# A change to a kernel

A Trainium2 kernel in Tile. Each change is traced through the code before it is run; then its result is given, and at the end why.

## The inputs

From the reference program:

~~~python
D_MODEL = 1024
BATCH = 1
SEQ = 2048
DEPTH = 1
HEAD_DIM = 64
MIX_WIDTH = D_MODEL
FOX_HEADS = (MIX_WIDTH // 2) // HEAD_DIM
SWA_Q_HEADS = (MIX_WIDTH // 2) // HEAD_DIM
SWA_KV_HEADS = 2
SWA_GROUP = SWA_Q_HEADS // SWA_KV_HEADS
WINDOW = 128
Q_BLOCK = 128
ROPE_THETA = 10000.0
RMS_EPS = 1e-6
FOX_W = FOX_HEADS * HEAD_DIM
SWA_W = SWA_Q_HEADS * HEAD_DIM
SWA_KV_W = SWA_KV_HEADS * HEAD_DIM
IN_SIZES = (FOX_W, FOX_W, FOX_W, FOX_HEADS, FOX_W, SWA_W, SWA_KV_W, SWA_KV_W, SWA_W)
IN_WIDTH = FOX_W * 4 + FOX_HEADS + SWA_W * 2 + SWA_KV_W * 2
kernel_name = "hybrid_fox_swa_sink_parallel_heads"
_drawn_inputs = setup_inputs
def setup_inputs(seed: int = 0) -> dict:
    key = jax.random.key(seed)
    ks = jax.random.split(key, 12)
    x = jax.random.normal(ks[0], (BATCH, SEQ, D_MODEL), jnp.float32)
    c = jax.random.normal(ks[1], (BATCH, D_MODEL), jnp.float32)
    positions = jnp.broadcast_to(jnp.arange(SEQ, dtype=jnp.int32)[None, :], (BATCH, SEQ))
    w_ada = jax.random.normal(ks[2], (DEPTH, D_MODEL, 3 * D_MODEL), jnp.float32) * (0.5 * D_MODEL ** -0.5)
    b_ada = jax.random.normal(ks[3], (DEPTH, 3 * D_MODEL), jnp.float32) * 0.02
    g_pre = 1.0 + 0.1 * jax.random.normal(ks[4], (DEPTH, D_MODEL), jnp.float32)
    w_in = jax.random.normal(ks[5], (DEPTH, D_MODEL, IN_WIDTH), jnp.float32) * D_MODEL ** -0.5
    b_fgate = jax.random.uniform(ks[6], (DEPTH, FOX_HEADS), jnp.float32, 1.0, 4.0)
    sinks = jax.random.normal(ks[7], (DEPTH, SWA_Q_HEADS), jnp.float32)
    w_out = jax.random.normal(ks[8], (DEPTH, MIX_WIDTH, D_MODEL), jnp.float32) * MIX_WIDTH ** -0.5
    g_post = 1.0 + 0.1 * jax.random.normal(ks[9], (DEPTH, D_MODEL), jnp.float32)
    return {"x": x, "c": c, "positions": positions, "w_ada": w_ada, "b_ada": b_ada,
            "g_pre": g_pre, "w_in": w_in, "b_fgate": b_fgate, "sinks": sinks,
            "w_out": w_out, "g_post": g_post}
def setup_inputs(seed=0):
    import zlib
    import numpy as np
    out = dict(_drawn_inputs(seed))
    spreads = {}
    factors = {'sinks': 8.0}
    for name, (base, spread) in spreads.items():
        noise = np.random.default_rng([zlib.crc32(name.encode()), seed]).standard_normal(out[name].shape)
        drawn = base * np.exp(spread * noise) if base else spread * noise
        out[name] = __import__('jax').numpy.asarray(drawn.astype(out[name].dtype))
    for name, factor in factors.items():
        out[name] = (out[name] * factor).astype(out[name].dtype)
    return out
~~~

## The kernel

This version passes the check below. Parts that the changes do not touch are left out, as marked.

~~~python
import math
from contextlib import ExitStack
import concourse.bass as bass
import concourse.tile as tile
from concourse import mybir
from concourse.bass_isa import ReduceOp
from concourse.masks import make_identity
from concourse._compat import with_exitstack
F32 = mybir.dt.float32
F32R = mybir.dt.float32r
F16 = mybir.dt.float16
BF16 = mybir.dt.bfloat16
I32 = mybir.dt.int32
AF = mybir.ActivationFunctionType
ALU = mybir.AluOpType
AX = mybir.AxisListType
P = 128
S = 2048
D = 1024
KT = D // P
NB = S // P
CH = 512
NCH = S // CH
HALF = 1024
EPS = 1e-6
PS_SCALE = 2.0 ** -25
NEG = -1.0e30
W_AHEAD = 400
EVAC_AHEAD = 1000
ROPE_AHEAD = 300
LIFT = 10.0 * math.log(2.0)
TWO_PI = 2.0 * math.pi
OFF_QA, OFF_KA, OFF_VA, OFF_FA, OFF_ZA = 0, 512, 1024, 1536, 1544
OFF_QB, OFF_KB, OFF_VB, OFF_ZB = 2056, 2568, 2696, 2824
@with_exitstack
def hybrid_layer(
    ctx: ExitStack,
    tc: tile.TileContext,
    x: bass.AP,
# ... lines 40 to 51 left out
):
    nc = tc.nc
    V, A, G, PE, SP = nc.vector, nc.scalar, nc.gpsimd, nc.tensor, nc.sync
    xs, os_ = x[0], out[0]
    w_ada0, w_in0, w_out0 = w_ada[0], w_in[0], w_out[0]
    DRAM = bass.MemoryType.DRAM
    PSUM = bass.MemoryType.PSUM
    dram = ctx.enter_context(tc.tile_pool(name="dram", bufs=1, space=DRAM))
    ps_s = ctx.enter_context(tc.tile_pool(name="ps_s", bufs=2, space=PSUM))
    ps_mm = ctx.enter_context(tc.tile_pool(name="ps_mm", bufs=2, space=PSUM))
    ps_pv = ctx.enter_context(tc.tile_pool(name="ps_pv", bufs=2, space=PSUM))
    const = ctx.enter_context(tc.tile_pool(name="const", bufs=1))
    small = ctx.enter_context(tc.tile_pool(name="small", bufs=4))
    o_d = [dram.tile([P, D], F32, name=f"o_d{t}") for t in range(NB)]
    z_d = dram.tile([KT, P, S], F32, name="z_d")
    cum_d = dram.tile([P, P], F32, name="cum_d")
    gg_d = dram.tile([P, D], F32, name="gg_d")
    def sm(n, tag):
        return small.tile([P, n], F32, tag=tag, name=tag)
    def pow2_floor(dst, src, bits_tag):
        t = sm(1, bits_tag)
        V.tensor_scalar(t[:], src, 1.0e-30, None, op0=ALU.max)
        V.tensor_scalar(dst.bitcast(I32), t[:].bitcast(I32), 0x7F800000, None, op0=ALU.bitwise_and)
    def rsqrt_mean(dst, ss, n):
        v = sm(n, "rs_v")
        V.tensor_scalar(v[:], ss, 1.0 / D, EPS, op0=ALU.mult, op1=ALU.add)
        y = sm(n, "rs_y")
        h = small.tile([P, n], I32, tag="rs_h", name="rs_h")
# ... lines 80 to 89 left out
    right = ExitStack()
    hpool = right.enter_context(tc.tile_pool(name="hpool", bufs=1, side="right"))
    wpool = right.enter_context(tc.tile_pool(name="wpool", bufs=2, side="right"))
    swx = ExitStack()
    swc = swx.enter_context(tc.tile_pool(name="swc", bufs=1, side="right"))
    hT = [hpool.tile([P, 2, KT, CH], F16, name=f"hT{i}") for i in range(NCH)]
    cosT = swc.tile([P, S], F32, name="cosT")
    sinT = swc.tile([P, S], F32, name="sinT")
    pH = const.tile([P, 1], F32, name="pH")
    Gp = const.tile([P, KT], F32, name="Gp")
    Shp = const.tile([P, KT], F32, name="Shp")
    def load_w(pieces, name, width=P):
        raw = wpool.tile([P, KT, width], F32, tag=f"wraw{width}", name=f"wr_{name}")
        o = 0
        for col0, n in pieces:
            SP.dma_start(raw[:, :, o:o + n], w_in0[:, col0:col0 + n].rearrange("(k p) n -> p k n", p=P))
            o += n
        with tc.high_priority(offset=W_AHEAD):
            mx = sm(1, "w_mx")
            V.tensor_reduce(mx[:], raw[:], axis=AX.XY, op=ALU.max, apply_absolute_value=True)
            mx2 = sm(1, "w_mx2")
            G.partition_all_reduce(mx2[:], mx[:], channels=P, reduce_op=ReduceOp.max)
            pw = sm(1, "w_pw")
            pow2_floor(pw[:], mx2[:], "w_p2")
            sw = sm(1, "w_sw")
            V.reciprocal(sw[:], pw[:])
            V.tensor_scalar(sw[:], sw[:], 2.0 ** 14, None, op0=ALU.mult)
            whl = wpool.tile([P, 2, KT, width], F16, tag=f"whl{width}", name=f"wh_{name}")
            A.activation(whl[:, 0], raw[:], AF.Identity, scale=sw[:])
            V.scalar_tensor_tensor(whl[:, 1], raw[:], sw[:], whl[:, 0], op0=ALU.mult, op1=ALU.subtract)
        return whl, pw
    def kappa(pw, name):
        kap = const.tile([P, 1], F32, name=f"kap_{name}")
        V.tensor_scalar(kap[:], pw[:], pH[:], 0.125, op0=ALU.mult, op1=ALU.mult)
        return kap
    ident = const.tile([P, P], F32, name="ident")
    identb = const.tile([P, P], BF16, name="identb")
    dmask = const.tile([P, P], BF16, name="dmask")
    bmask = const.tile([P, 2 * P], F32, name="bmask")
    bfg = const.tile([P, 8], F32, name="bfg")
    snk = const.tile([P, 8], F32, name="snk")
    with tc.tile_pool(name="start", bufs=1) as st, tc.tile_pool(name="xin", bufs=7) as xin, \
            tc.tile_pool(name="hst", bufs=3) as hst, tc.tile_pool(name="wad", bufs=2) as wad:
        rows = st.tile([P, P], F32, name="rows")
# ... lines 134 to 138 left out
        def load_x(t):
            xt[t] = xin.tile([P, D], F32, tag="xt", name=f"xt{t}")
            SP.dma_start(xt[t][:], xs[t * P:(t + 1) * P, :])
        for t in range(4):
            load_x(t)
        make_identity(nc, ident)
        V.tensor_copy(identb[:], ident[:])
        ones = st.tile([P, P], F32, name="ones")
        V.memset(ones[:], 1.0)
        pt = ps_mm.tile([P, CH], F32, tag="mm", name="pt")
        PE.transpose(pt[:, :P], rows[:], ident[:])
        cols = st.tile([P, 40], F32, name="cols")
        V.tensor_copy(cols[:], pt[:, :40])
        th = st.tile([P, KT], F32, name="th")
        A.activation(th[:], cols[:, 0:8], AF.Tanh, scale=0.5)
        hc = st.tile([P, KT], F32, name="hc")
        V.tensor_scalar(hc[:], cols[:, 0:8], 0.5, None, op0=ALU.mult)
        sil = st.tile([P, KT], F32, name="sil")
        V.scalar_tensor_tensor(sil[:], th[:], 1.0, hc[:], op0=ALU.add, op1=ALU.mult)
        acc = st.tile([P, 2 * D], F32, name="acc")
        for k in range(KT):
            wa = wad.tile([P, 2 * D], F32, tag="wa", name=f"wa{k}")
# ... lines 161 to 165 left out
        pm = ps_mm.tile([P, CH], F32, tag="mm", name="pm")
        for j in range(16):
            PE.matmul(pm[:, j:j + 1], acc[:, j * P:(j + 1) * P], ones[:, 0:1], start=True, stop=True)
        mod = st.tile([P, 16], F32, name="mod")
        V.tensor_tensor(mod[:], pm[:, 0:16], cols[:, 16:32], op=ALU.add)
        gcol = st.tile([P, KT], F32, name="gcol")
        V.scalar_tensor_tensor(gcol[:], mod[:, 8:16], 1.0, cols[:, 8:16], op0=ALU.add, op1=ALU.mult)
        absg = st.tile([P, KT], F32, name="absg")
        V.scalar_tensor_tensor(absg[:], gcol[:], -1.0, gcol[:], op0=ALU.mult, op1=ALU.max)
        abss = st.tile([P, KT], F32, name="abss")
        V.scalar_tensor_tensor(abss[:], mod[:, 0:8], -1.0, mod[:, 0:8], op0=ALU.mult, op1=ALU.max)
        bnd = st.tile([P, KT], F32, name="bnd")
        V.scalar_tensor_tensor(bnd[:], absg[:], 32.0, abss[:], op0=ALU.mult, op1=ALU.add)
        bmx = st.tile([P, 1], F32, name="bmx")
        V.tensor_reduce(bmx[:], bnd[:], axis=AX.X, op=ALU.max)
        bmx2 = st.tile([P, 1], F32, name="bmx2")
        G.partition_all_reduce(bmx2[:], bmx[:], channels=P, reduce_op=ReduceOp.max)
        pow2_floor(pH[:], bmx2[:], "p2t")
        ipH = st.tile([P, 1], F32, name="ipH")
        V.reciprocal(ipH[:], pH[:])
        V.tensor_scalar(ipH[:], ipH[:], 2.0 ** 14, None, op0=ALU.mult)
        V.tensor_scalar(Gp[:], gcol[:], ipH[:], None, op0=ALU.mult)
        V.tensor_scalar(Shp[:], mod[:, 0:8], ipH[:], None, op0=ALU.mult)
        early = {}
        for ci in range(NCH):
            ss = sm(4, "ss")
            rst = sm(4, "rst")
            for u in range(4):
                t = ci * 4 + u
                if t >= 4:
                    load_x(t)
                junk = hst.tile([P, D], BF16, tag="junk", name="junk")
# ... lines 198 to 206 left out
            for k2 in range(KT // 2):
                px = ps_s.tile([P, 2, CH], F32, tag="s", name="px")
# ... lines 209 to 212 left out
                for kk in range(2):
                    k = k2 * 2 + kk
                    hf = hst.tile([P, CH], F32, tag="hf", name="hf")
# ... lines 216 to 224 left out
        zero = st.tile([P, 2 * P], F32, name="zero")
        V.memset(zero[:], 0.0)
        bm1 = st.tile([P, 2 * P], F32, name="bm1")
# ... lines 228 to 231 left out
        with tc.high_priority(offset=ROPE_AHEAD):
            posi = st.tile([P, CH], I32, name="posi")
            ifr = st.tile([P, 1], F32, name="ifr")
# ... lines 235 to 237 left out
            ang = st.tile([P, CH], F32, name="ang")
            kh = st.tile([P, CH], F32, name="kh")
            kl = st.tile([P, CH], F32, name="kl")
            V.tensor_copy(ang[:], posi[:])
            V.tensor_scalar(ang[:], ang[:], ifr[:], None, op0=ALU.mult)
            MAGIC = 1.5 * 2.0 ** 23
# ... lines 244 to 258 left out
            PI_IN = 3.1415925
            V.tensor_scalar(ang[:], ang[:], PI_IN, -PI_IN, op0=ALU.min, op1=ALU.max)
            sp_ = st.tile([P, CH], F32, name="sp_")
            sn_ = st.tile([P, CH], F32, name="sn_")
            cs_ = st.tile([P, CH], F32, name="cs_")
# ... lines 264 to 273 left out
        gpb = st.tile([P, D], F32, name="gpb")
        SP.dma_start(gpb[:], g_post[0].partition_broadcast(P))
        bgb = st.tile([P, D], F32, name="bgb")
        SP.dma_start(bgb[:], b_ada[0, 2 * D:3 * D].partition_broadcast(P))
        for k in range(KT):
            wa = wad.tile([P, 2 * D], F32, tag="wa", name=f"wg{k}")
# ... lines 280 to 284 left out
        gg = st.tile([P, D], F32, name="gg")
        for n in range(2):
            pg = ps_mm.tile([P, CH], F32, tag="mm", name="pg")
            PE.matmul(pg[:], ones[:], acc[:, n * CH:(n + 1) * CH], start=True, stop=True)
            V.tensor_tensor(gg[:, n * CH:(n + 1) * CH], pg[:], bgb[:, n * CH:(n + 1) * CH], op=ALU.add)
        V.tensor_tensor(gg[:], gg[:], gpb[:], op=ALU.mult)
        SP.dma_start(gg_d[:], gg[:])
        dm32 = st.tile([P, P], F32, name="dm32")
        G.affine_select(dm32[:], zero[:, :P], [[-1, P]], ALU.is_ge, NEG, base=0, channel_multiplier=1)
        V.tensor_copy(dmask[:], dm32[:])
        triu = st.tile([P, P], F32, name="triu")
        G.affine_select(triu[:], ones[:], [[1, P]], ALU.is_ge, 0.0, base=0, channel_multiplier=-1)
        wf, pwf = load_w([(OFF_FA, 8)], "fa", 8)
        kap_f = kappa(pwf, "fa")
        kf = const.tile([P, 1], F32, name="kf")
        V.tensor_scalar(kf[:], kap_f[:], PS_SCALE, None, op0=ALU.mult)
        pf = ps_mm.tile([P, NB, 2, 8], F32, tag="mm", name="pf")
        for t in range(NB):
            ci, o = t // 4, (t % 4) * P
            for k in range(KT):
                PE.matmul(pf[:, t], hT[ci][:, 0, k, o:o + P], wf[:, :, k, :], start=(k == 0), stop=False)
                PE.matmul(pf[:, t, 0], hT[ci][:, 1, k, o:o + P], wf[:, 0, k, :], start=False, stop=(k == KT - 1))
        fl = st.tile([P, NB, 8], F32, name="fl")
# ... lines 308 to 310 left out
        nf = st.tile([P, NB, 8], F32, name="nf")
        V.tensor_scalar(nf[:], fl[:], -1.0, None, op0=ALU.mult)
        na = st.tile([P, NB, 8], F32, name="na")
# ... lines 314 to 316 left out
        ls = st.tile([P, NB, 8], F32, name="ls")
        V.scalar_tensor_tensor(ls[:], nf[:], 0.0, na[:], op0=ALU.max, op1=ALU.add)
        lsf = ls[:].rearrange("p t h -> p (t h)")
        pc = ps_mm.tile([P, CH], F32, tag="mm", name="pc")
        PE.matmul(pc[:, 0:P], triu[:], lsf, start=True, stop=True)
        PE.matmul(pc[:, P:2 * P], ones[:], lsf, start=True, stop=True)
        cm = st.tile([P, 2, NB, 8], F32, name="cm")
        V.tensor_copy(cm[:].rearrange("p a t h -> p (a t h)"), pc[:, 0:2 * P])
        tot = st.tile([P, 8], F32, name="tot")
        V.memset(tot[:], 0.0)
        cs = st.tile([P, 8, NB], F32, name="cs")
        for t in range(NB):
            V.tensor_tensor(cs[:, :, t], cm[:, 0, t, :], tot[:], op=ALU.add)
            V.tensor_tensor(tot[:], tot[:], cm[:, 1, t, :], op=ALU.add)
        pt2 = ps_mm.tile([P, CH], F32, tag="mm", name="pt2")
        PE.transpose(pt2[:, :P], cs[:].rearrange("p h t -> p (h t)"), ident[:])
        cr = st.tile([P, P], F32, name="cr")
        V.tensor_copy(cr[:], pt2[:, :P])
        SP.dma_start(cum_d[:], cr[:])
    att = ExitStack()
    def att_pool(name, bufs):
        return att.enter_context(tc.tile_pool(name=name, bufs=bufs, reuse_waits="tile"))
    op_ = att_pool("op", 2)
    stp = att_pool("stp", 3)
    abp = att_pool("abp", 4)
    kp = att_pool("kp", 5)
    vp = att_pool("vp", 3)
    php = att_pool("php", 4)
    ptp = att_pool("ptp", 3)
    def project(whl, evac):
        for ci in range(NCH):
            ps = ps_mm.tile([P, CH], F32, tag="mm", name="psmm")
            for k in range(KT):
                for n, (a, b) in enumerate(((0, 0), (0, 1), (1, 0))):
                    PE.matmul(ps[:], whl[:, a, k, :], hT[ci][:, b, k, :],
                              start=(k == 0 and n == 0), stop=(k == KT - 1 and n == 2))
            with tc.high_priority(offset=EVAC_AHEAD):
                evac(ci, ps)
    def split_psum(ps, hi, lo):
        A.activation(hi, ps, AF.Copy, scale=PS_SCALE)
        V.scalar_tensor_tensor(lo, ps, PS_SCALE, hi, op0=ALU.mult, op1=ALU.subtract)
    def stack_q(stg, dst, r0, o):
        c_ = slice(o, o + CH)
        SP.dma_start(dst[0:64, :, c_], stg[r0:r0 + 64, :, :])
        SP.dma_start(dst[64:128, 0, c_], stg[r0:r0 + 64, 1, :])
        SP.dma_start(dst[64:128, 1, c_], stg[r0:r0 + 64, 0, :])
    def stack_k(stg, dst, r0, o):
        SP.dma_start(dst[0:64, o:o + CH], stg[r0:r0 + 64, 0, :])
        SP.dma_start(dst[64:128, o:o + CH], stg[r0:r0 + 64, 1, :])
    def project_v(col0, name):
        whl, pw = early.pop("vb") if name == "vb" else load_w([(col0, P)], name)
        kap = kappa(pw, name)
        tiles = []
        def evac(ci, ps):
            stg = stp.tile([P, 2, CH], F16, tag="st", name="stv")
            split_psum(ps[:], stg[:, 0, :], stg[:, 1, :])
            if ci % 2 == 0:
                tiles.append(vp.tile([P, 2, 2, 4, P], F16, tag="v", name="vt"))
            SP.dma_start_transpose(tiles[-1][:, ci % 2].rearrange("p a b c -> p (a b) c"),
                                   stg[:].rearrange("p a n -> p (a n)"))
        project(whl, evac)
        return tiles, kap
    def v_block(tiles, kb, hl):
        return tiles[kb // 8][:, (kb // 4) % 2, hl, kb % 4, :]
    def project_z(col0, kt, name):
        whl, pw = load_w([(col0, P)], name)
        cz = const.tile([P, 1], F32, name=f"cz_{name}")
        V.tensor_scalar(cz[:], pw[:], pH[:], 2.0 ** -29, op0=ALU.mult, op1=ALU.mult)
        def evac(ci, ps):
            t = op_.tile([P, CH], F32, tag="tz", name="tz")
            A.activation(t[:], ps[:], AF.Tanh, scale=cz[:])
            V.scalar_tensor_tensor(t[:], t[:], 1.0, ps[:], op0=ALU.add, op1=ALU.mult)
            SP.dma_start(z_d[kt, :, ci * CH:(ci + 1) * CH], t[:])
        project(whl, evac)
        return cz
    with tc.tile_pool(name="swt", bufs=2, reuse_waits="tile") as swt, \
            tc.tile_pool(name="sws", bufs=4, reuse_waits="tile") as sws:
        def rope_evac(ci, ps, stg):
            cols_ = slice(ci * CH, (ci + 1) * CH)
            qf = swt.tile([P, CH], F32, tag="qf", name="qf")
            A.activation(qf[:], ps[:], AF.Copy, scale=PS_SCALE)
            qs = swt.tile([P, CH], F32, tag="qs", name="qs")
            for r in range(4):
                SP.dma_start(qs[32 * r:32 * r + 32, :], qf[32 * (r ^ 1):32 * (r ^ 1) + 32, :])
            V.tensor_tensor(qf[:], qf[:], cosT[:, cols_], op=ALU.mult)
            G.tensor_tensor(qs[:], qs[:], sinT[:, cols_], op=ALU.mult)
            V.tensor_tensor(qf[:], qf[:], qs[:], op=ALU.add)
            A.activation(stg[:, 0, :], qf[:], AF.Copy)
            V.tensor_tensor(stg[:, 1, :], qf[:], stg[:, 0, :], op=ALU.subtract)
        wk, pwk = early.pop("kb")
        kap_k = kappa(pwk, "kb")
        kst = [[kp.tile([P, HALF], F16, tag="k", name=f"kb{g}") for g in range(2)] for _ in range(2)]
        def evac_kb(ci, ps):
            stg = stp.tile([P, 2, CH], F16, tag="st", name="stk")
            rope_evac(ci, ps, stg)
            for g in range(2):
                stack_k(stg, kst[ci // 2][g], 64 * g, (ci % 2) * CH)
        project(wk, evac_kb)
        vtl, kap_v = project_v(OFF_VB, "vb")
        for j in range(4):
# ... lines 417 to 419 left out
            def evac_qb(ci, ps):
                stg = stp.tile([P, 2, CH], F16, tag="st", name="stq")
                rope_evac(ci, ps, stg)
                for h in range(2):
                    if ci % 2 == 0:
                        ab[h, ci // 2] = abp.tile([P, 2, HALF], F16, tag="ab", name="ab")
                    stack_q(stg, ab[h, ci // 2], 64 * h, (ci % 2) * CH)
# ... lines 427 to 429 left out
            scl = const.tile([P, 1], F32, name=f"scl_b{j}")
            V.tensor_scalar(scl[:], kap_q[:], kap_k[:], 0.125, op0=ALU.mult, op1=ALU.mult)
            fac = const.tile([P, 1], F32, name=f"fac_b{j}")
            V.tensor_tensor(fac[:], kap_v[:], cz[:], op=ALU.mult)
            for i in range(NB):
# ... lines 435 to 438 left out
                pss = ps_s.tile([P, 2, 2 * P], F32, tag="s", name="pss")
                sm_ = sws.tile([P, 2, 2 * P], F32, tag="ss", name="sm_")
# ... lines 441 to 460 left out
                ph = php.tile([P, 2 * HALF], F16, tag="ph", name="phb")
# ... lines 462 to 471 left out
                ptt = ptp.tile([P, 16, P], F16, tag="pt", name="ptb")
                SP.dma_start_transpose(ptt[:, :4 * nk, :], ph[:, :4 * w])
                po = ps_pv.tile([P, 2, 64], F32, tag="pv", name="pob")
                for h in range(2):
                    for b in range(nk):
                        for n, (pp_, vv) in enumerate(((0, 0), (0, 1), (1, 0))):
                            PE.matmul(po[:, h, :], ptt[:, (pp_ * 2 + h) * nk + b, :],
                                      v_block(vtl, k0 + b, vv)[:, 64 * g:64 * g + 64],
                                      start=(b == 0 and n == 0), stop=(b == nk - 1 and n == 2))
                on = op_.tile([P, P], F32, tag="on", name="on")
                for h in range(2):
                    V.tensor_scalar(on[:, h * 64:(h + 1) * 64], po[:, h, :], rinv[:, h:h + 1], fac[:],
                                    op0=ALU.mult, op1=ALU.mult)
                SP.dma_start(o_d[i][:, (4 + j) * P:(5 + j) * P], on[:])
    swx.close()
    with tc.tile_pool(name="fxc", bufs=2, side="right", reuse_waits="tile") as fxc, \
            tc.tile_pool(name="fxs", bufs=3, side="right", reuse_waits="tile") as fxs:
        vtl = cz = kap_v = None
        for hd in range(8):
            ab, ks = [], []
            def evac_qk(ci, ps):
                stg = stp.tile([P, 2, CH], F16, tag="st", name="stq")
                split_psum(ps[:], stg[:, 0, :], stg[:, 1, :])
                if ci % 2 == 0:
                    ab.append(abp.tile([P, 2, HALF], F16, tag="ab", name="ab"))
                    ks.append(kp.tile([P, HALF], F16, tag="k", name="ka"))
                stack_k(stg, ks[-1], 64, (ci % 2) * CH)
                stack_q(stg, ab[-1], 0, (ci % 2) * CH)
            wqk, pwqk = load_w([(OFF_QA + hd * 64, 64), (OFF_KA + hd * 64, 64)], f"qk{hd}")
            project(wqk, evac_qk)
            kap = kappa(pwqk, f"qk{hd}")
            hh = hd % 2
            if hh == 0:
                vtl, kap_v = project_v(OFF_VA + hd * 64, f"va{hd}")
                cz = project_z(OFF_ZA + hd * 64, hd // 2, f"za{hd}")
                fac = const.tile([P, 1], F32, name=f"fac_a{hd}")
                V.tensor_tensor(fac[:], kap_v[:], cz[:], op=ALU.mult)
            scl = const.tile([P, 1], F32, name=f"scl_a{hd}")
            V.tensor_scalar(scl[:], kap[:], kap[:], 0.125, op0=ALU.mult, op1=ALU.mult)
            isc = const.tile([P, 1], F32, name=f"isc_a{hd}")
            V.reciprocal(isc[:], scl[:])
            nsc = const.tile([P, 1], F32, name=f"nsc_a{hd}")
            V.tensor_scalar(nsc[:], scl[:], -1.0, None, op0=ALU.mult)
            cb = fxc.tile([P, S], F32, tag="cb", name="cb")
            SP.dma_start(cb[:], cum_d[hd * NB:(hd + 1) * NB, :].rearrange("t n -> (t n)").partition_broadcast(P))
            G.tensor_scalar(cb[:], cb[:], isc[:], None, op0=ALU.mult)
            for i in range(NB):
                n_k = (i + 1) * P
                qo = (i % 8) * P
                q = ab[i // 8]
                po = ps_pv.tile([P, 64], F32, tag="pv", name="poa")
                s32 = fxs.tile([P, S], F32, tag="s32", name="s32")
                m = sm(2, "a_m")
                npc = (n_k + HALF - 1) // HALF
                for pc_ in range(npc):
                    lo_k = pc_ * HALF
                    hi_k = min(n_k, lo_k + HALF)
                    pss = ps_s.tile([P, HALF], F32, tag="s", name="psa")
                    for o in range(lo_k, hi_k, CH):
                        e = min(o + CH, hi_k)
                        r = slice(o - lo_k, e - lo_k)
                        PE.matmul(pss[:, r], q[:, 0, qo:qo + P], ks[pc_][:, r], start=True, stop=False)
                        if e == n_k:
                            PE.matmul(pss[:, e - P - lo_k:e - lo_k], identb[:], dmask[:], start=False, stop=False)
                        PE.matmul(pss[:, r], q[:, 1, qo:qo + P], ks[pc_][:, r], start=False, stop=True)
                    V.tensor_tensor_reduce(s32[:, lo_k:hi_k], pss[:, 0:hi_k - lo_k], cb[:, lo_k:hi_k], scale=1.0,
                                           scalar=-3.0e38, op0=ALU.add, op1=ALU.max, accum_out=m[:, pc_:pc_ + 1])
                nb_ = sm(1, "a_nb")
                if npc == 2:
                    V.tensor_tensor(m[:, 0:1], m[:, 0:1], m[:, 1:2], op=ALU.max)
                V.tensor_scalar(nb_[:], m[:, 0:1], nsc[:], LIFT, op0=ALU.mult, op1=ALU.add)
                rs = sm(2, "a_rs")
                for pc_ in range(npc):
                    lo_k = pc_ * HALF
                    hi_k = min(n_k, lo_k + HALF)
                    w = hi_k - lo_k
                    nk = w // P
                    ph = php.tile([P, 2 * HALF], F16, tag="ph", name="pha")
                    A.activation(ph[:, 0:w], s32[:, lo_k:hi_k], AF.Exp, scale=scl[:], bias=nb_[:])
                    A.activation(s32[:, lo_k:hi_k], s32[:, lo_k:hi_k], AF.Exp, scale=scl[:], bias=nb_[:],
                                 accum_out=rs[:, pc_:pc_ + 1])
                    V.tensor_tensor(ph[:, w:2 * w], s32[:, lo_k:hi_k], ph[:, 0:w], op=ALU.subtract)
                    ptt = ptp.tile([P, 16, P], F16, tag="pt", name="pta")
                    SP.dma_start_transpose(ptt[:, :2 * nk, :], ph[:, :2 * w])
                    for b in range(nk):
                        for n, (pp_, vv) in enumerate(((0, 0), (0, 1), (1, 0))):
                            PE.matmul(po[:], ptt[:, pp_ * nk + b, :],
                                      v_block(vtl, pc_ * 8 + b, vv)[:, 64 * hh:64 * hh + 64],
                                      start=(pc_ == 0 and b == 0 and n == 0),
                                      stop=(pc_ == npc - 1 and b == nk - 1 and n == 2))
                if npc == 2:
                    V.tensor_tensor(rs[:, 0:1], rs[:, 0:1], rs[:, 1:2], op=ALU.add)
                rinv = sm(1, "a_ri")
                V.reciprocal(rinv[:], rs[:, 0:1])
                on = op_.tile([P, 64], F32, tag="ona", name="ona")
                V.tensor_scalar(on[:], po[:], rinv[:], fac[:], op0=ALU.mult, op1=ALU.mult)
                SP.dma_start(o_d[i][:, hd * 64:(hd + 1) * 64], on[:])
    right.close()
    att.close()
    def out_pool(name, bufs, side):
        return ctx.enter_context(tc.tile_pool(name=name, bufs=bufs, side=side, reuse_waits="tile"))
    wo = out_pool("wo", 1, "right")
    wor = out_pool("wor", 2, "right")
    oin = out_pool("oin", 2, "left")
    yp = out_pool("yp", 2, "left")
    wohl = wo.tile([P, 2, KT, D], F32R, name="wohl")
    for k in range(KT):
        raw = wor.tile([P, D], F32, tag="raw", name="woraw")
        SP.dma_start(raw[:], w_out0[k * P:(k + 1) * P, :])
        A.activation(wohl[:, 0, k, :], raw[:], AF.Copy)
        V.tensor_tensor(wohl[:, 1, k, :], raw[:], wohl[:, 0, k, :].bitcast(F32), op=ALU.subtract)
    gg = wo.tile([P, D], F32, name="gg2")
    SP.dma_start(gg[:], gg_d[:])
    for t in range(NB):
        rows_ = slice(t * P, (t + 1) * P)
        onat = oin.tile([P, D], F32, tag="onat", name="onat")
        SP.dma_start(onat[:], o_d[t][:])
        zc = oin.tile([P, KT, P], F32, tag="zc", name="zc")
        SP.dma_start(zc[:], z_d[:, :, rows_].rearrange("k p n -> p k n"))
        pot = ps_s.tile([P, KT, P], F32, tag="s", name="pot")
# ... lines 592 to 594 left out
        ohl = oin.tile([P, 2, KT, P], F32R, tag="ohl", name="ohl")
        A.activation(ohl[:, 0], zc[:], AF.Copy)
        V.tensor_tensor(ohl[:, 1], zc[:], ohl[:, 0].bitcast(F32), op=ALU.subtract)
        xr = yp.tile([P, D], F32, tag="xr", name="xr")
        SP.dma_start(xr[:], xs[rows_, :])
        yg = yp.tile([P, D], F32, tag="yg", name="yg")
        ss = sm(2, "y_ss")
        for n in range(2):
            py = ps_mm.tile([P, CH], F32, tag="mm", name="py")
# ... lines 604 to 608 left out
            junk = yp.tile([P, CH], BF16, tag="yj", name="yj")
# ... lines 610 to 616 left out
_INS = ["x", "c", "positions", "w_ada", "b_ada", "g_pre", "w_in", "b_fgate", "sinks", "w_out", "g_post"]
_OUTS = [((1, S, D), "float32")]
def kernel(**inputs):
# ... lines 620 to 626 left out
    for name in _INS:
        a = _np.ascontiguousarray(inputs[name])
        arrays[f"in_{name}_dram"] = a
        args.append(nc.dram_tensor(f"in_{name}_dram", a.shape, _mybir.dt.from_np(a.dtype), kind="ExternalInput").ap())
    freq = _np.array([[10000.0 ** (-(j % 32) / 32.0)] for j in range(P)], _np.float32)
    arrays["in_freq_dram"] = freq
    args.append(nc.dram_tensor("in_freq_dram", freq.shape, _mybir.dt.from_np(freq.dtype), kind="ExternalInput").ap())
    for i, (shape, dtype) in enumerate(_OUTS):
        dt = _mybir.dt.from_np(_np.dtype(dtype))
        args.append(nc.dram_tensor(f"out_{i}_dram", shape, dt, kind="ExternalOutput").ap())
# ... lines 637 to 641 left out
~~~

## The check

Each version is built for the chip and then run in the instruction-level simulator with its race detector on. The run must end, and the outputs must be finite and agree with the reference within bounds. A version can fail by a data race, a semaphore race, a deadlock, NaN or inf, wrong values, a read of memory that it has not written, or a refusal by the build. The simulator fills memory that was never written with NaN and refuses most reads of bytes that still belong to an earlier tile. Tile gives a tile its slot at its first write; tiles of one tag take their slots in the order in which the code first writes them, while other ready work may be reordered; a deadlock over slots is found when the kernel is built.

## Change 1, to the kernel above

~~~diff
--- before.py
+++ after.py
@@ -29,6 +29,9 @@
 EVAC_AHEAD = 1000
 ROPE_AHEAD = 300
 LIFT = 10.0 * math.log(2.0)
+LIFT_A = 3.0 * math.log(2.0)
+XA, XB, XC = 2.0 ** 15, 2.0 ** 6, 2.0 ** -5
+XM, XR, VW = 66, 69, 129
 TWO_PI = 2.0 * math.pi
 OFF_QA, OFF_KA, OFF_VA, OFF_FA, OFF_ZA = 0, 512, 1024, 1536, 1544
 OFF_QB, OFF_KB, OFF_VB, OFF_ZB = 2056, 2568, 2696, 2824
@@ -57,14 +60,14 @@
     DRAM = bass.MemoryType.DRAM
     PSUM = bass.MemoryType.PSUM
     dram = ctx.enter_context(tc.tile_pool(name="dram", bufs=1, space=DRAM))
-    ps_s = ctx.enter_context(tc.tile_pool(name="ps_s", bufs=2, space=PSUM))
     ps_mm = ctx.enter_context(tc.tile_pool(name="ps_mm", bufs=2, space=PSUM))
-    ps_pv = ctx.enter_context(tc.tile_pool(name="ps_pv", bufs=2, space=PSUM))
+    ph1 = ExitStack()
+    ps_s = ph1.enter_context(tc.tile_pool(name="ps_s", bufs=2, space=PSUM, reuse_waits="tile"))
+    ps_pv = ph1.enter_context(tc.tile_pool(name="ps_pv", bufs=2, space=PSUM, reuse_waits="tile"))
     const = ctx.enter_context(tc.tile_pool(name="const", bufs=1))
     small = ctx.enter_context(tc.tile_pool(name="small", bufs=4))
     o_d = [dram.tile([P, D], F32, name=f"o_d{t}") for t in range(NB)]
     z_d = dram.tile([KT, P, S], F32, name="z_d")
-    cum_d = dram.tile([P, P], F32, name="cum_d")
     gg_d = dram.tile([P, D], F32, name="gg_d")
     def sm(n, tag):
         return small.tile([P, n], F32, tag=tag, name=tag)
@@ -98,7 +101,7 @@
     pH = const.tile([P, 1], F32, name="pH")
     Gp = const.tile([P, KT], F32, name="Gp")
     Shp = const.tile([P, KT], F32, name="Shp")
-    def load_w(pieces, name, width=P):
+    def load_w(pieces, name, width=P, dst=None, floor=None):
         raw = wpool.tile([P, KT, width], F32, tag=f"wraw{width}", name=f"wr_{name}")
         o = 0
         for col0, n in pieces:
@@ -111,10 +114,14 @@
             G.partition_all_reduce(mx2[:], mx[:], channels=P, reduce_op=ReduceOp.max)
             pw = sm(1, "w_pw")
             pow2_floor(pw[:], mx2[:], "w_p2")
+            if floor is not None:
+                V.tensor_tensor(pw[:], pw[:], floor[:], op=ALU.max)
             sw = sm(1, "w_sw")
             V.reciprocal(sw[:], pw[:])
             V.tensor_scalar(sw[:], sw[:], 2.0 ** 14, None, op0=ALU.mult)
-            whl = wpool.tile([P, 2, KT, width], F16, tag=f"whl{width}", name=f"wh_{name}")
+            whl = dst
+            if dst is None:
+                whl = wpool.tile([P, 2, KT, width], F16, tag=f"whl{width}", name=f"wh_{name}")
             A.activation(whl[:, 0], raw[:], AF.Identity, scale=sw[:])
             V.scalar_tensor_tensor(whl[:, 1], raw[:], sw[:], whl[:, 0], op0=ALU.mult, op1=ALU.subtract)
         return whl, pw
@@ -124,6 +131,11 @@
         return kap
     ident = const.tile([P, P], F32, name="ident")
     identb = const.tile([P, P], BF16, name="identb")
+    identh = const.tile([P, P], F16, name="identh")
+    dmaskT = const.tile([P, P], BF16, name="dmaskT")
+    lift = const.tile([P, 1], F32, name="lift")
+    pfl = const.tile([P, 1], F32, name="pfl")
+    csum = const.tile([P, 8, NB], F32, name="csum")
     dmask = const.tile([P, P], BF16, name="dmask")
     bmask = const.tile([P, 2 * P], F32, name="bmask")
     bfg = const.tile([P, 8], F32, name="bfg")
@@ -143,6 +155,8 @@
             load_x(t)
         make_identity(nc, ident)
         V.tensor_copy(identb[:], ident[:])
+        V.tensor_copy(identh[:], ident[:])
+        V.memset(lift[:], LIFT_A)
         ones = st.tile([P, P], F32, name="ones")
         V.memset(ones[:], 1.0)
         pt = ps_mm.tile([P, CH], F32, tag="mm", name="pt")
@@ -183,6 +197,7 @@
         pow2_floor(pH[:], bmx2[:], "p2t")
         ipH = st.tile([P, 1], F32, name="ipH")
         V.reciprocal(ipH[:], pH[:])
+        V.tensor_scalar(pfl[:], ipH[:], 0.5, None, op0=ALU.mult)
         V.tensor_scalar(ipH[:], ipH[:], 2.0 ** 14, None, op0=ALU.mult)
         V.tensor_scalar(Gp[:], gcol[:], ipH[:], None, op0=ALU.mult)
         V.tensor_scalar(Shp[:], mod[:, 0:8], ipH[:], None, op0=ALU.mult)
@@ -292,6 +307,9 @@
         dm32 = st.tile([P, P], F32, name="dm32")
         G.affine_select(dm32[:], zero[:, :P], [[-1, P]], ALU.is_ge, NEG, base=0, channel_multiplier=1)
         V.tensor_copy(dmask[:], dm32[:])
+        dm32t = st.tile([P, P], F32, name="dm32t")
+        G.affine_select(dm32t[:], zero[:, :P], [[1, P]], ALU.is_ge, NEG, base=0, channel_multiplier=-1)
+        V.tensor_copy(dmaskT[:], dm32t[:])
         triu = st.tile([P, P], F32, name="triu")
         G.affine_select(triu[:], ones[:], [[1, P]], ALU.is_ge, 0.0, base=0, channel_multiplier=-1)
         wf, pwf = load_w([(OFF_FA, 8)], "fa", 8)
@@ -324,25 +342,20 @@
         V.tensor_copy(cm[:].rearrange("p a t h -> p (a t h)"), pc[:, 0:2 * P])
         tot = st.tile([P, 8], F32, name="tot")
         V.memset(tot[:], 0.0)
-        cs = st.tile([P, 8, NB], F32, name="cs")
         for t in range(NB):
-            V.tensor_tensor(cs[:, :, t], cm[:, 0, t, :], tot[:], op=ALU.add)
+            V.tensor_tensor(csum[:, :, t], cm[:, 0, t, :], tot[:], op=ALU.add)
             V.tensor_tensor(tot[:], tot[:], cm[:, 1, t, :], op=ALU.add)
-        pt2 = ps_mm.tile([P, CH], F32, tag="mm", name="pt2")
-        PE.transpose(pt2[:, :P], cs[:].rearrange("p h t -> p (h t)"), ident[:])
-        cr = st.tile([P, P], F32, name="cr")
-        V.tensor_copy(cr[:], pt2[:, :P])
-        SP.dma_start(cum_d[:], cr[:])
     att = ExitStack()
-    def att_pool(name, bufs):
-        return att.enter_context(tc.tile_pool(name=name, bufs=bufs, reuse_waits="tile"))
+    swa = ExitStack()
+    def att_pool(name, bufs, stack=att):
+        return stack.enter_context(tc.tile_pool(name=name, bufs=bufs, reuse_waits="tile"))
     op_ = att_pool("op", 2)
     stp = att_pool("stp", 3)
-    abp = att_pool("abp", 4)
-    kp = att_pool("kp", 5)
-    vp = att_pool("vp", 3)
-    php = att_pool("php", 4)
-    ptp = att_pool("ptp", 3)
+    abp = att_pool("abp", 4, swa)
+    kp = att_pool("kp", 5, swa)
+    vp = att_pool("vp", 3, swa)
+    php = att_pool("php", 4, swa)
+    ptp = att_pool("ptp", 3, swa)
     def project(whl, evac):
         for ci in range(NCH):
             ps = ps_mm.tile([P, CH], F32, tag="mm", name="psmm")
@@ -484,90 +497,140 @@
                                     op0=ALU.mult, op1=ALU.mult)
                 SP.dma_start(o_d[i][:, (4 + j) * P:(5 + j) * P], on[:])
     swx.close()
-    with tc.tile_pool(name="fxc", bufs=2, side="right", reuse_waits="tile") as fxc, \
-            tc.tile_pool(name="fxs", bufs=3, side="right", reuse_waits="tile") as fxs:
-        vtl = cz = kap_v = None
+    swa.close()
+    ph1.close()
+    with tc.tile_pool(name="ps_mx", bufs=2, space=PSUM, reuse_waits="tile") as ps_mx, \
+            tc.tile_pool(name="ps_st", bufs=3, space=PSUM, reuse_waits="tile") as ps_st, \
+            tc.tile_pool(name="ps_po", bufs=1, space=PSUM, reuse_waits="tile") as ps_po, \
+            tc.tile_pool(name="fxv", bufs=1, side="right", reuse_waits="tile") as fxv, \
+            tc.tile_pool(name="fxq", bufs=2, side="right", reuse_waits="tile") as fxq, \
+            tc.tile_pool(name="fxp", bufs=3, side="right", reuse_waits="tile") as fxp:
+        vt = fxv.tile([P, NB, 8, VW], F16, name="vt")
+        V.memset(vt[:, :, :, 64:65], 1.0)
+        kap_v = []
+        with tc.tile_pool(name="fxw", bufs=1, side="right", reuse_waits="tile") as fxw:
+            whv = fxw.tile([P, 2, KT, 512], F16, name="whv")
+            for j in range(4):
+                _, pw = load_w([(OFF_VA + j * P, P)], f"va{j}", dst=whv[:, :, :, j * P:(j + 1) * P])
+                kap_v.append(kappa(pw, f"va{j}"))
+            for t in range(NB):
+                ci, o = t // 4, (t % 4) * P
+                psv = ps_mm.tile([P, CH], F32, tag="mm", name="psv")
+                for k in range(KT):
+                    for n, (a, b) in enumerate(((0, 0), (1, 0), (0, 1))):
+                        PE.matmul(psv[:], hT[ci][:, a, k, o:o + P], whv[:, b, k, :],
+                                  start=(k == 0 and n == 0), stop=(k == KT - 1 and n == 2))
+                with tc.high_priority(offset=EVAC_AHEAD):
+                    pv8 = psv[:].rearrange("p (h d) -> p h d", h=8)
+                    A.activation(vt[:, t, :, 0:64], pv8, AF.Copy, scale=PS_SCALE)
+                    V.scalar_tensor_tensor(vt[:, t, :, 65:VW], pv8, PS_SCALE, vt[:, t, :, 0:64],
+                                           op0=ALU.mult, op1=ALU.subtract)
+        lk = fxv.tile([P, NB, XR], F16, name="lk")
+        V.memset(lk[:], 0.0)
+        V.memset(lk[:, :, 66:67], XA)
+        V.memset(lk[:, :, 67:68], XB)
+        lq = [fxv.tile([P, 4, XR], F16, name=f"lq{n}") for n in range(2)]
+        for n in range(2):
+            V.memset(lq[n][:], 0.0)
+            V.memset(lq[n][:, :, 64:65], XA)
+            V.memset(lq[n][:, :, 65:66], XB)
+            V.memset(lq[n][:, :, 68:69], XC)
+        def ext_rows(src, dst):
+            px = ps_mm.tile([P, CH], F32, tag="mm", name="px")
+            for u in range(4):
+                PE.matmul(px[0:XR, u * P:(u + 1) * P], src[:, u, :], identh[:], start=True, stop=True)
+            A.activation(dst, px[64:XR, :], AF.Copy)
         for hd in range(8):
-            ab, ks = [], []
+            T = fxq.tile([P, 4, S], F16, tag="T", name="T")
             def evac_qk(ci, ps):
+                cols_ = slice(ci * CH, (ci + 1) * CH)
                 stg = stp.tile([P, 2, CH], F16, tag="st", name="stq")
                 split_psum(ps[:], stg[:, 0, :], stg[:, 1, :])
-                if ci % 2 == 0:
-                    ab.append(abp.tile([P, 2, HALF], F16, tag="ab", name="ab"))
-                    ks.append(kp.tile([P, HALF], F16, tag="k", name="ka"))
-                stack_k(stg, ks[-1], 64, (ci % 2) * CH)
-                stack_q(stg, ab[-1], 0, (ci % 2) * CH)
-            wqk, pwqk = load_w([(OFF_QA + hd * 64, 64), (OFF_KA + hd * 64, 64)], f"qk{hd}")
-            project(wqk, evac_qk)
+                for n in range(2):
+                    SP.dma_start(T[0:64, n, cols_], stg[0:64, 0, :])
+                SP.dma_start(T[64:128, 1, cols_], stg[0:64, 1, :])
+                SP.dma_start(T[0:64, 2:4, cols_], stg[64:128, :, :])
+                SP.dma_start(T[64:128, 3, cols_], stg[64:128, 0, :])
+            wqk, pwqk = load_w([(OFF_QA + hd * 64, 64), (OFF_KA + hd * 64, 64)], f"qk{hd}", floor=pfl)
             kap = kappa(pwqk, f"qk{hd}")
-            hh = hd % 2
-            if hh == 0:
-                vtl, kap_v = project_v(OFF_VA + hd * 64, f"va{hd}")
-                cz = project_z(OFF_ZA + hd * 64, hd // 2, f"za{hd}")
-                fac = const.tile([P, 1], F32, name=f"fac_a{hd}")
-                V.tensor_tensor(fac[:], kap_v[:], cz[:], op=ALU.mult)
             scl = const.tile([P, 1], F32, name=f"scl_a{hd}")
             V.tensor_scalar(scl[:], kap[:], kap[:], 0.125, op0=ALU.mult, op1=ALU.mult)
             isc = const.tile([P, 1], F32, name=f"isc_a{hd}")
             V.reciprocal(isc[:], scl[:])
-            nsc = const.tile([P, 1], F32, name=f"nsc_a{hd}")
-            V.tensor_scalar(nsc[:], scl[:], -1.0, None, op0=ALU.mult)
-            cb = fxc.tile([P, S], F32, tag="cb", name="cb")
-            SP.dma_start(cb[:], cum_d[hd * NB:(hd + 1) * NB, :].rearrange("t n -> (t n)").partition_broadcast(P))
-            G.tensor_scalar(cb[:], cb[:], isc[:], None, op0=ALU.mult)
-            for i in range(NB):
-                n_k = (i + 1) * P
-                qo = (i % 8) * P
-                q = ab[i // 8]
-                po = ps_pv.tile([P, 64], F32, tag="pv", name="poa")
-                s32 = fxs.tile([P, S], F32, tag="s32", name="s32")
-                m = sm(2, "a_m")
-                npc = (n_k + HALF - 1) // HALF
-                for pc_ in range(npc):
-                    lo_k = pc_ * HALF
-                    hi_k = min(n_k, lo_k + HALF)
-                    pss = ps_s.tile([P, HALF], F32, tag="s", name="psa")
-                    for o in range(lo_k, hi_k, CH):
-                        e = min(o + CH, hi_k)
-                        r = slice(o - lo_k, e - lo_k)
-                        PE.matmul(pss[:, r], q[:, 0, qo:qo + P], ks[pc_][:, r], start=True, stop=False)
-                        if e == n_k:
-                            PE.matmul(pss[:, e - P - lo_k:e - lo_k], identb[:], dmask[:], start=False, stop=False)
-                        PE.matmul(pss[:, r], q[:, 1, qo:qo + P], ks[pc_][:, r], start=False, stop=True)
-                    V.tensor_tensor_reduce(s32[:, lo_k:hi_k], pss[:, 0:hi_k - lo_k], cb[:, lo_k:hi_k], scale=1.0,
-                                           scalar=-3.0e38, op0=ALU.add, op1=ALU.max, accum_out=m[:, pc_:pc_ + 1])
-                nb_ = sm(1, "a_nb")
-                if npc == 2:
-                    V.tensor_tensor(m[:, 0:1], m[:, 0:1], m[:, 1:2], op=ALU.max)
-                V.tensor_scalar(nb_[:], m[:, 0:1], nsc[:], LIFT, op0=ALU.mult, op1=ALU.add)
-                rs = sm(2, "a_rs")
-                for pc_ in range(npc):
-                    lo_k = pc_ * HALF
-                    hi_k = min(n_k, lo_k + HALF)
-                    w = hi_k - lo_k
-                    nk = w // P
-                    ph = php.tile([P, 2 * HALF], F16, tag="ph", name="pha")
-                    A.activation(ph[:, 0:w], s32[:, lo_k:hi_k], AF.Exp, scale=scl[:], bias=nb_[:])
-                    A.activation(s32[:, lo_k:hi_k], s32[:, lo_k:hi_k], AF.Exp, scale=scl[:], bias=nb_[:],
-                                 accum_out=rs[:, pc_:pc_ + 1])
-                    V.tensor_tensor(ph[:, w:2 * w], s32[:, lo_k:hi_k], ph[:, 0:w], op=ALU.subtract)
-                    ptt = ptp.tile([P, 16, P], F16, tag="pt", name="pta")
-                    SP.dma_start_transpose(ptt[:, :2 * nk, :], ph[:, :2 * w])
-                    for b in range(nk):
-                        for n, (pp_, vv) in enumerate(((0, 0), (0, 1), (1, 0))):
-                            PE.matmul(po[:], ptt[:, pp_ * nk + b, :],
-                                      v_block(vtl, pc_ * 8 + b, vv)[:, 64 * hh:64 * hh + 64],
-                                      start=(pc_ == 0 and b == 0 and n == 0),
-                                      stop=(pc_ == npc - 1 and b == nk - 1 and n == 2))
-                if npc == 2:
-                    V.tensor_tensor(rs[:, 0:1], rs[:, 0:1], rs[:, 1:2], op=ALU.add)
-                rinv = sm(1, "a_ri")
-                V.reciprocal(rinv[:], rs[:, 0:1])
-                on = op_.tile([P, 64], F32, tag="ona", name="ona")
-                V.tensor_scalar(on[:], po[:], rinv[:], fac[:], op0=ALU.mult, op1=ALU.mult)
-                SP.dma_start(o_d[i][:, hd * 64:(hd + 1) * 64], on[:])
+            project(wqk, evac_qk)
+            cv = sm(NB, "a_cv")
+            V.tensor_scalar(cv[:], csum[:, hd, :], isc[:], None, op0=ALU.mult)
+            for col, x_, nx in ((64, XA, True), (65, XB, True), (68, XC, False)):
+                V.tensor_scalar(lk[:, :, col], cv[:], 1.0 / x_, None, op0=ALU.mult)
+                if nx:
+                    cv2 = sm(NB, "a_cv")
+                    V.scalar_tensor_tensor(cv2[:], lk[:, :, col], -x_, cv[:], op0=ALU.mult, op1=ALU.add)
+                    cv = cv2
+            for c_ in range(NCH):
+                ext_rows(lk[:, 4 * c_:4 * c_ + 4, :], T[64:XR, 2, c_ * CH:(c_ + 1) * CH])
+            if hd % 2 == 0:
+                cz = project_z(OFF_ZA + hd * 64, hd // 2, f"za{hd}")
+                fac = const.tile([P, 1], F32, name=f"fac_a{hd}")
+                V.tensor_tensor(fac[:], kap_v[hd // 2][:], cz[:], op=ALU.mult)
+            for ci in range(NCH):
+                m = sm(16, "a_m")
+                m3 = m[:].rearrange("p (u c) -> p u c", u=4)
+                for u in range(4):
+                    i = 4 * ci + u
+                    for pc in range(ci + 1):
+                        w = CH if pc < ci else (u + 1) * P
+                        mx = ps_mx.tile([P, CH], F32, tag="mx", name="mx")
+                        PE.matmul(mx[:, :w], T[0:XM, 0, i * P:(i + 1) * P], T[0:XM, 2, pc * CH:pc * CH + w],
+                                  start=True, stop=pc < ci)
+                        if pc == ci:
+                            PE.matmul(mx[:, w - P:w], identb[:], dmask[:], start=False, stop=True)
+                        V.tensor_reduce(m3[:, u, pc:pc + 1], mx[:, :w], axis=AX.X, op=ALU.max)
+                if ci:
+                    m4 = sm(4, "a_m4")
+                    V.tensor_reduce(m4[:], m3[:, :, 0:ci + 1], axis=AX.X, op=ALU.max)
+                    m4 = m4[:]
+                else:
+                    m4 = m3[:, :, 0]
+                lq_ = lq[(hd * NCH + ci) % 2]
+                V.tensor_scalar(lq_[:, :, 66], m4, -1.0 / XA, None, op0=ALU.mult)
+                mr = sm(4, "a_mr")
+                V.scalar_tensor_tensor(mr[:], lq_[:, :, 66], XA, m4, op0=ALU.mult, op1=ALU.add)
+                V.tensor_scalar(lq_[:, :, 67], mr[:], -1.0 / XB, None, op0=ALU.mult)
+                ext_rows(lq_, T[64:XR, 0, ci * CH:(ci + 1) * CH])
+                po = ps_po.tile([P, 4, 65], F32, tag="po", name="poa")
+                nb_ = 4 * ci + 4
+                for b in range(nb_):
+                    u0 = max(0, b - 4 * ci)
+                    o, w = u0 * P, CH - u0 * P
+                    kb_ = slice(b * P, (b + 1) * P)
+                    qc = slice(ci * CH + o, (ci + 1) * CH)
+                    diag = b >= 4 * ci
+                    st_ = ps_st.tile([P, CH], F32, tag="st", name="sta")
+                    PE.matmul(st_[:, :w], T[:, 3, kb_], T[:, 1, qc], start=True, stop=False)
+                    PE.matmul(st_[:, :w], T[0:XR, 2, kb_], T[0:XR, 0, qc], start=False, stop=not diag)
+                    if diag:
+                        PE.matmul(st_[:, 0:P], identb[:], dmaskT[:], start=False, stop=True)
+                    p32 = fxp.tile([P, CH], F32, tag="p32", name="p32")
+                    A.activation(p32[:, :w], st_[:, :w], AF.Exp, scale=scl[:], bias=lift[:])
+                    ph = fxp.tile([P, 2, CH], F16, tag="ph", name="pha")
+                    A.activation(ph[:, 0, :w], st_[:, :w], AF.Exp, scale=scl[:], bias=lift[:])
+                    V.tensor_tensor(ph[:, 1, :w], p32[:, :w], ph[:, 0, :w], op=ALU.subtract)
+                    for u in range(u0, 4):
+                        pq = slice((u - u0) * P, (u - u0 + 1) * P)
+                        last = b == 4 * ci + u
+                        PE.matmul(po[:, u, :], ph[:, 0, pq], vt[:, b, hd, 0:65], start=(b == 0 and u == 0), stop=False)
+                        PE.matmul(po[:, u, 0:64], ph[:, 0, pq], vt[:, b, hd, 65:VW], start=False, stop=False)
+                        PE.matmul(po[:, u, :], ph[:, 1, pq], vt[:, b, hd, 0:65], start=False, stop=last)
+                rinv = sm(4, "a_ri")
+                V.reciprocal(rinv[:], po[:, :, 64])
+                V.tensor_scalar(rinv[:], rinv[:], fac[:], None, op0=ALU.mult)
+                on = op_.tile([P, 4, 64], F32, tag="ona", name="ona")
+                V.tensor_tensor(on[:], po[:, :, 0:64], rinv[:].unsqueeze(2).broadcast_to([P, 4, 64]), op=ALU.mult)
+                for u in range(4):
+                    SP.dma_start(o_d[4 * ci + u][:, hd * 64:(hd + 1) * 64], on[:, u, :])
     right.close()
     att.close()
+    ps_s = ctx.enter_context(tc.tile_pool(name="ps_o", bufs=2, space=PSUM, reuse_waits="tile"))
     def out_pool(name, bufs, side):
         return ctx.enter_context(tc.tile_pool(name=name, bufs=bufs, side=side, reuse_waits="tile"))
     wo = out_pool("wo", 1, "right")
~~~

### Trace

1. Hunks in order.
   - Constants: `LIFT_A`, `XA/XB/XC`, `XM=66`, `XR=69`, `VW=129`.
   - Pools: `ps_s` and `ps_pv` move into `ph1` with tile-wise reuse; `cum_d` is removed.
   - `load_w`: new `dst` and `floor`.
   - New const tiles: `identh`, `dmaskT`, `lift`, `pfl`, `csum`.
   - Start block: writes `identh` and `lift`, then `pfl` from `ipH`, then `dmaskT` through `dm32t`.
   - Cumulative sums: they stay in `csum`; the transpose and the DRAM store go.
   - `abp`, `kp`, `vp`, `php`, `ptp` move to the stack `swa`.
   - Fox phase rewritten: PSUM pools `ps_mx`, `ps_st`, `ps_po`; SBUF pools `fxv`, `fxq`, `fxp`, `fxw`; tiles `vt`, `whv`, `lk`, `lq`, `T`, `p32`, `ph`.
   - Tail: `ps_o` replaces `ps_s`.

2. PSUM banks. Phase one: `ps_mm` 2, `ps_s` two tiles of 4 KiB = 4, `ps_pv` 2, total 8. Fox phase: `ps_mm` 2, `mx` 2, `st` 3, `po` one tile of 4*65*4 = 1040 bytes = 1 bank, total 8. Tail: `ps_mm` 2 and `ps_o` two tiles of 8*128*4 = 4 KiB = 4, total 6. All fit in 8 banks.

3. Fox-phase SBUF.
   - `hT` is 4*16 KiB = 64 KiB; `wpool` about 17 KiB; `vt` 16*8*129*2 = 33024 bytes; `T` 2*16 KiB; `fxp` 3*(2+2) KiB; `whv` 16 KiB; `lk` and `lq` about 3 KiB. That is about 177 KiB.
   - The left side holds `op` 7 KiB, `stp` 6 KiB, plus const and small, which are a few KiB each.
   - The sum is near 197 KiB, under the roughly 208 KiB available. The start block's total depends on lines left out; its visible growth is below 2 KiB, so it is not summed.

4. `load_w` with `dst`. `whl[:, 0]` on `whv[:, :, :, j*P:(j+1)*P]` is `[P, KT, 128]`, the shape of `raw`. All four column groups are written before `psv` reads `whv[:, b, k, :]`. `floor=pfl` is written in the start block as `V.tensor_scalar(pfl[:], ipH[:], 0.5, ...)`, directly after the reciprocal and before the 2^14 rescale. Both reads have their writer.

5. V projection. For t=0, t=7 and t=15, `ci` is 0, 1, 3 and `o` is 0, 384, 384. `lhsT` is `[128 k, 128 rows]` and the moving operand `[128 k, 512]`, giving one full bank. The pairs (0,0), (1,0), (0,1) are hi*hi, lo*hi, hi*lo. Columns 0:64 take the high part, 64 the memset ones, 65:129 the low part: 64 wide. The layout matches the later slices `0:65` and `65:VW`.

6. `po` accumulation. Could the u=1 group add to stale data, since only `b == 0 and u == 0` has `start`? The first write clears the whole bank's written-bits over all four quadrants, because its output spans 128 partitions. By the written bits alone, at ci=0, b=0 the u=1 write then overwrites. The second matmul, on columns 0:64, adds. No later `start` falls in that tile. This is the Trainium skill's PSUM idiom of one `first_mm` per bank with disjoint columns, so the suspicion is answered.

7. Layout of `T[P, 4, S]` as filled by `evac_qk`, per `cols_`:
   - `SP.dma_start(T[0:64, n, cols_], stg[0:64, 0, :])`, n=0,1: high q in planes 0 and 1, partitions 0..63.
   - `T[64:128, 1]`: low q.
   - `T[0:64, 2:4]`: high k in plane 2, low k in plane 3.
   - `T[64:128, 3]`: high k.

   So `T[:, 3]` against `T[:, 1]` gives k_lo*q_hi + k_hi*q_lo, reading 128 partitions that are all written. Partitions 64 and up of planes 0 and 2 get nothing from these DMAs.

8. Extension rows for k. `lk` columns 64, 65 and 68 hold the split of `cv`; 66 and 67 hold `XA` and `XB`. `ext_rows(lk[:, 4*c_:4*c_+4, :], T[64:XR, 2, ...])` runs for c_=0..3. Each matmul has `src[:, u, :]` `[128, 69]` stationary and `identh` `[128,128]` moving, so the output is 69 partitions by 128. The activation moves px[64:69] to T[64:69] in plane 2, starting at partition 64 on both sides. Plane 2 rows 64..68 are complete over all 2048 columns before the ci loop.

9. Extension rows for q. The only writer of `T[64:XR, 0, ...]` is `ext_rows(lq_, T[64:XR, 0, ci * CH:(ci + 1) * CH])`. Where does it sit relative to the max pass? In trip ci the order is:
   - `PE.matmul(mx[:, :w], T[0:XM, 0, i * P:(i + 1) * P], T[0:XM, 2, ...])` for u=0..3;
   - `V.tensor_reduce(m3...)`;
   - `lq_[:, :, 66]` and `lq_[:, :, 67]` from m;
   - `ext_rows(lq_, ...)`.

   The max matmul takes `XM = 66` partitions of plane 0, that is 0..65. Rows 64 and 65 should hold `XA` and `XB`.

10. First trip, hd=0, ci=0, u=0, pc=0: w=128, and the stationary operand is `T[0:66, 0, 0:128]`. Partitions 0..63 come from the DMA. Partitions 64 and 65 of plane 0, columns 0..127, have had no write: not in `evac_qk`, not by a memset (in the Fox phase only `vt`, `lk` and `lq` are memset), not by `ext_rows(lk...)`, which goes to plane 2. The constants in `lq` columns 64 and 65 reach `T` only through the later `ext_rows(lq_)`.

11. Could the writer be reordered ahead of the read? It cannot: the lines that fill `lq_[:, :, 66]` depend on `m`, which depends on this matmul. The read comes first on every schedule. ci=1 reads `T[0:66, 0, 512:640]` with the same gap, since ci=0's call wrote only columns 0..511. At ci=3 the columns 1536..2047 are equally unwritten. A second buffer for hd=1 repeats it; by hd=2 the slot holds hd=0's rows, but as an earlier tile's bytes.

12. What the simulator sees: this hunk is printed without gaps, so no unseen line fills these rows. The bytes either were never written or belong to an earlier tile from the start or sliding-window phase. In either case the read is refused. Both are a read before any write of this tile.

13. Remaining places. `st_` reads `T[0:XR, 0, qc]` after `ext_rows(lq_)` for the same ci, so all 69 rows are written. `dmaskT` has its affine select with reversed signs, the transposed mask. `on` and `rinv` have shapes `[P,4,64]` and `[P,4]`. `swa.close()` and `ph1.close()` come after the last sliding-window use. Nothing earlier fails.

14. Weighing. The pool and bank changes hold. The read of `T[64:66, 0, ...]` before its writer is certain, on the first max matmul of head 0, ahead of any output effect. The forecast is a failure by reading memory that the tile has not written.

Verdict before the run: it reads memory that it has not written, or goes out of bounds (chance of passing: 4 in 100).

### Result

The version read memory that it had not written, or went out of bounds.

~~~text
RuntimeError: Attempt to read data for sbuf tensor T_6245 (id: 1056) accessed memory that's potentially conflicting with
  - vt_1449 (line 387, id: 229)
  - phb_5532 (line 474, id: 988)
~~~

## Why change 1 failed

Another version passed the same check. Against the failing version:

~~~diff
--- before.py
+++ after.py
@@ -503,7 +503,7 @@
             tc.tile_pool(name="ps_st", bufs=3, space=PSUM, reuse_waits="tile") as ps_st, \
             tc.tile_pool(name="ps_po", bufs=1, space=PSUM, reuse_waits="tile") as ps_po, \
             tc.tile_pool(name="fxv", bufs=1, side="right", reuse_waits="tile") as fxv, \
-            tc.tile_pool(name="fxq", bufs=2, side="right", reuse_waits="tile") as fxq, \
+            tc.tile_pool(name="fxq", bufs=1, side="right", reuse_waits="tile") as fxq, \
             tc.tile_pool(name="fxp", bufs=3, side="right", reuse_waits="tile") as fxp:
         vt = fxv.tile([P, NB, 8, VW], F16, name="vt")
         V.memset(vt[:, :, :, 64:65], 1.0)
@@ -540,8 +540,12 @@
             for u in range(4):
                 PE.matmul(px[0:XR, u * P:(u + 1) * P], src[:, u, :], identh[:], start=True, stop=True)
             A.activation(dst, px[64:XR, :], AF.Copy)
+        Ts = [fxq.tile([P, 4, S], F16, name=f"T{n}") for n in range(2)]
+        for n in range(2):
+            for c_ in range(NCH):
+                ext_rows(lq[0], Ts[n][64:XR, 0, c_ * CH:(c_ + 1) * CH])
         for hd in range(8):
-            T = fxq.tile([P, 4, S], F16, tag="T", name="T")
+            T = Ts[hd % 2]
             def evac_qk(ci, ps):
                 cols_ = slice(ci * CH, (ci + 1) * CH)
                 stg = stp.tile([P, 2, CH], F16, tag="st", name="stq")
@@ -617,7 +621,7 @@
                     V.tensor_tensor(ph[:, 1, :w], p32[:, :w], ph[:, 0, :w], op=ALU.subtract)
                     for u in range(u0, 4):
                         pq = slice((u - u0) * P, (u - u0 + 1) * P)
-                        last = b == 4 * ci + u
+                        last = b == nb_ - 1
                         PE.matmul(po[:, u, :], ph[:, 0, pq], vt[:, b, hd, 0:65], start=(b == 0 and u == 0), stop=False)
                         PE.matmul(po[:, u, 0:64], ph[:, 0, pq], vt[:, b, hd, 65:VW], start=False, stop=False)
                         PE.matmul(po[:, u, :], ph[:, 1, pq], vt[:, b, hd, 0:65], start=False, stop=last)
~~~

The message names a read of `T` that overlaps bytes of `vt_1449` and `phb_5532`. These are likely `project_v`'s `vt` from `vp` and `phb` from `php`, sliding-window tiles released by `swa.close()`. It does not name the instruction; likely it is the first max matmul.

That matmul takes `T[0:XM, 0, i * P:(i + 1) * P]` with `XM` = 66, so partitions 0 to 65 of plane 0. `evac_qk` fills only `T[0:64, n, cols_]` there. Rows 64 and 65 come only from `ext_rows(lq_, T[64:XR, 0, ...])`, after `lq_[:, :, 66]` is computed from `m`, which this same matmul produces. The read therefore precedes the write, and the bytes are still an earlier tile's. The rule against such reads is the check's.

In the repair, `Ts` holds two lasting tiles (hence `bufs=1`). Before head 0, `ext_rows(lq[0], Ts[n][64:XR, 0, ...])` fills all 2048 columns with `XA` and `XB`; later calls rewrite the same constants. This cures the fault. The other changed line, `last = b == nb_ - 1`, alters only the `stop` flags of the `po` matmuls and no read of `T`.

A chip would be harmed too (not run): for heads 0 and 1 stale F16 bits stand in for `XA` and `XB`, so the subtracted maximum is wrong and the exponent can overflow or vanish.

The trace in hindsight. The forecast was right. Steps 9 to 11 decided it: the 66-partition read, the late `ext_rows(lq_)`, and the dependence on `m` that fixes the order. Step 12 left two ways open, never-written bytes or another tile's bytes. The message settles it for the second, with sliding-window tiles as owners. Step 3 skipped the start block's total, which rests on left-out lines, and estimated const and small; the run got past building, so space was not the obstacle.

To carry over. When a fresh tile is filled row group by row group, list the partitions each matmul slice takes and find a writer for each before it. Look hardest where constant rows share one write with rows computed from that matmul's result.
